# A change to a kernel

A Trainium2 kernel in raw Bass. Each change is traced through the code before it is run; then its result is given, and at the end why.

## The inputs

From the reference program:

~~~python
D_MODEL = 1024
BATCH = 1
SEQ = 256
DEPTH = 1
GDN_HEADS = 4
GDN_HEAD_DIM = 128
MLSTM_HEADS = 4
MLSTM_HEAD_DIM = 128
GDN_W = GDN_HEADS * GDN_HEAD_DIM
MLSTM_W = MLSTM_HEADS * MLSTM_HEAD_DIM
CONV_WIDTH = 4
GDN_CHUNK = 64
MLSTM_CHUNK = 64
PROJ_SIZES = (3 * GDN_W, GDN_W, GDN_HEADS, GDN_HEADS,
              2 * MLSTM_W, MLSTM_W, MLSTM_W, MLSTM_HEADS, MLSTM_HEADS)
PROJ_DIM = sum(PROJ_SIZES)
MEM_TOKENS = 256
XA_HEADS = 4
XA_HEAD_DIM = D_MODEL // XA_HEADS
PEER_HEADS = 8
PEER_N_KEYS = 128
PEER_N_EXPERTS = PEER_N_KEYS * PEER_N_KEYS
PEER_TOPK = 16
PEER_HALF = 128
PEER_QUERY_DIM = 2 * PEER_HALF
PEER_BLOCK = 128
NORM_EPS = 1e-6
DEPTH_2 = 2
N_A_LAYERS = DEPTH_2 // 2
N_B_LAYERS = DEPTH_2 - N_A_LAYERS
DN_ALPHA = (2.0 * DEPTH_2) ** 0.25
DN_BETA = (8.0 * DEPTH_2) ** -0.25
LN_EPS = 1e-5
FFN_DIM = int(math.ceil(8 * D_MODEL / 3 / 256)) * 256
SGU_HIDDEN = 4 * D_MODEL
SGU_HALF = SGU_HIDDEN // 2
SGU_GROUPS = 8
SGU_GROUP_DIM = SGU_HALF // SGU_GROUPS
def setup_inputs(seed=0):
    out = dict(first_inputs(seed))
    for name, value in second_inputs(seed + 1).items():
        if name != "x":
            out[name + "_2"] = value
    return out
def setup_inputs(seed=0):
    import zlib
    import numpy as np
    out = dict(_drawn_inputs(seed))
    spreads = {}
    factors = {'norm_mix_w': 5.847,
     'gdn_norm_w': 8.0,
     'mlstm_i_bias': 23.307,
     'mlstm_norm_w': 54.413,
     'norm_xa_w': 8.0,
     'norm_mem_w': 8.0,
     'norm_ffn_w': 64.0,
     'norm_final_w': 24.575,
     'rel_table_2': 3.962,
     'sgu_ln_g_2': 8.0,
     'sgu_ln_b_2': 51.489,
     'sgu_b_s_2': 4.709,
     'cmp_b1_2': 24.497}
    for name, (base, spread) in spreads.items():
        noise = np.random.default_rng([zlib.crc32(name.encode()), seed]).standard_normal(out[name].shape)
        drawn = base * np.exp(spread * noise) if base else spread * noise
        out[name] = jnp.asarray(drawn.astype(out[name].dtype))
    for name, factor in factors.items():
        out[name] = (out[name] * factor).astype(out[name].dtype)
    return out
~~~

## The kernel

This version passes the check below. Parts that the changes do not touch are left out, as marked.

~~~python
from contextlib import ExitStack, contextmanager
import numpy as np
import concourse.bass as bass
from concourse import mybir
F32 = mybir.dt.float32
U32 = mybir.dt.uint32
F32R = mybir.dt.float32r
ALU = mybir.AluOpType
ACT = mybir.ActivationFunctionType
AX_X = mybir.AxisListType.X
P = 128
D = 1024
SEQ = 256
TILES = SEQ // P
DC = D // P
COLS = 256
SLOT = DC * COLS
RING = 3
BUFFERS = 3
# ... lines 20 to 23 left out
HD = 128
CHUNK = 64
NCHUNK = SEQ // CHUNK
GW = HEADS * HD
PAIRS = HEADS * TILES
PEER_HEADS = 8
# ... lines 30 to 33 left out
SGU_HALF = 2048
# ... lines 35 to 63 left out
        ends = np.arange(NCMP)[None, :] * CMP_STRIDE + CMP_LEN - 1
# ... lines 65 to 79 left out
class Signals:
    def __init__(self, nc, ctx, size):
        self.pools = [[ctx.enter_context(nc.semaphore(f"stage_{'even' if n == 0 else 'odd'}_{m}"))
                       for m in range(size)] for n in range(2)]
        self.stage = 0
        self.taken = 0
    def new(self):
        self.taken += 1
        return self.pools[self.stage % 2][self.taken - 1]
    def next_stage(self):
        self.stage += 1
        self.taken = 0
# ... lines 92 to 95 left out
class Weights:
    def __init__(self, ring, loaded, used):
        self.ring, self.loaded, self.used = ring, loaded, used
        self.segments = []
        self.count = 0
        self.issued = 0
        self.taken = 0
        self.hold = 1 << 30
# ... lines 104 to 111 left out
    def slot(self, g):
        return self.ring[:, g % RING, :]
    def panel(self, g):
        return self.ring[:, g % RING, :].rearrange("p (c n) -> p c n", c=DC)
    def rows(self, g):
        return self.ring[:, g % RING, :].rearrange("p (r n) -> p r n", r=2)
    def _one(self, sp, g, source, unit, turn):
        r = g % RING
        if g >= RING:
            sp.wait_ge(self.used[r], turn)
        src = source(unit)
# ... lines 123 to 125 left out
        sp.dma_start(dst, src).then_inc(self.loaded[r], 16)
    def issue(self, sp, end):
        end = min(end, self.count)
        while self.issued < end:
            g = self.issued
            start, units, sources = [s for s in self.segments if s[0] <= g][-1]
            per = len(sources)
            body = RING // per
            u, k = divmod(g - start, per)
            last = min(start + units * per, end)
            turns = (last - g) // RING
            if k == 0 and per == RING and turns >= 3 and g >= RING:
                with sp.Fori(0, turns) as i:
                    for b in range(body):
                        for kk in range(per):
                            at = g + b * per + kk
                            self._one(sp, at, sources[kk], u + b + body * i, at // RING + i)
                self.issued += turns * RING
            else:
                self._one(sp, g, sources[k], u, g // RING)
                self.issued += 1
class Split:
    def __init__(self, k, ctx, name, shape):
        self.hi = k.sb(ctx, name + "_hi", shape, F32R)
        self.lo = k.sb(ctx, name + "_lo", shape, F32R)
    def at(self, *index):
        return self.hi[index], self.lo[index]
# ... lines 153 to 162 stand in the diff
            act.wait_ge(self.eaten, n - BUFFERS + 1 + per * i)
        for half in range(2):
# ... lines 165 to 174 stand in the diff
    def ready(self, pe, n, i=0, per=0):
        g = self.g0 + n
        pe.wait_ge(self.k.w.used[g % RING], g // RING + per // RING * i + 1)
    def panel(self, n):
        return [self.parts[:, n % BUFFERS, q, :].rearrange("p (c n) -> p c n", c=DC) for q in range(2)]
    def rows(self, n):
# ... lines 181 to 186 stand in the diff
    pe.matmul(out, lh, rl, start=False, stop=False)
    return pe.matmul(out, ll, rh, start=False, stop=stop)
def split_high(act, dst, src, scale=1.0):
    return act.activation(dst, src, ACT.Copy, scale=scale)
def split_low(dve, dst, src, hi, scale=1.0):
    return dve.scalar_tensor_tensor(dst, src, scale, hi.bitcast(F32), ALU.mult, ALU.subtract)
class Program:
# ... lines 194 to 199 stand in the diff
        used = [ctx.enter_context(nc.semaphore(f"slot_used_{r}")) for r in range(RING)]
        self.w = Weights(ring, loaded, used)
        self.x = self.sb(ctx, "x_natural", [P, TILES, D])
        self.xT = Split(self, ctx, "x_transposed", [P, DC, SEQ])
        self.ident = self.sb(ctx, "ident", [P, P])
        self.ones = self.sb(ctx, "ones", [P, P])
        self.cols = self.sb(ctx, "parameter_columns", [P, 120])
        self.eps = self.sb(ctx, "epsilons", [P, 2])
        self.stored = ctx.enter_context(nc.semaphore("output_stored"))
        self.expert_landed = [ctx.enter_context(nc.semaphore(f"expert_rows_landed_{n}")) for n in range(6)]
        self.bias_stored = ctx.enter_context(nc.semaphore("bias_rows_stored"))
        self.bias_spread = ctx.enter_context(nc.semaphore("bias_spread"))
        self.boot = ctx.enter_context(nc.semaphore("booted"))
        self.psum = ctx.enter_context(nc.psum_tensor("banks", [P, 8, 512], F32))
    def sb(self, ctx, name, shape, dt=F32):
        self.names[name] = self.names.get(name, 0) + 1
        if self.names[name] > 1:
            name = f"{name}_{self.names[name]}"
        return ctx.enter_context(self.nc.sbuf_tensor(name, shape, dt))
    def dump(self, name, src):
        if name in self.dumps:
            with self.stage() as block:
                done = self.sig.new()
# ... lines 223 to 238 left out
def use_slot(pe, k, g, turn=None):
    pe.wait_ge(k.w.loaded[g % RING], 16 * ((g // RING if turn is None else turn) + 1))
def used_slot(engine, k, g, turn=None):
    engine.wait_ge(k.w.used[g % RING], (g // RING if turn is None else turn) + 1)
# ... lines 243 to 253 left out
def load_parameters(k):
    a = k.a
    rows = [(a["norm_mix_w"][0], DC), (a["norm_xa_w"][0], DC), (a["norm_mem_w"][0], DC), (a["norm_ffn_w"][0], DC)]
    at = 0
    with ExitStack() as ctx, k.stage() as block:
# ... lines 259 to 268 left out
        def _(act):
            n = 0
            for v, chunks in rows:
# ... lines 272 to 281 left out
        def _(pe):
            pe.wait_ge(landed, 48)
            pe.wait_ge(rows_landed, 16 * (len(rows) + 9))
            pe.transpose(k.psum[:, 0, 0:116], raw[0:116, :], k.ident[0:116, 0:116]).then_inc(turned, 1)
        @block.vector
        def _(dve):
            dve.memset(k.eps[:, 0:1], EPS).then_inc(k.boot, 1)
            dve.memset(k.eps[:, 1:2], LN_EPS).then_inc(k.boot, 1)
            dve.wait_ge(turned, 1)
            dve.tensor_copy(k.cols[:, 0:116], k.psum[:, 0, 0:116]).then_inc(k.boot, 1)
        @block.gpsimd
# ... lines 293 to 300 stand in the diff
            ins.then_inc(ready, 1)
def norm_transpose(k, src, dst, col):
    with ExitStack() as ctx, k.stage() as block:
        xn = k.sb(ctx, "normed", [P, TILES, D])
        stat = k.sb(ctx, "row_stats", [P, 3, TILES])
        turned = k.sb(ctx, "normed_T", [P, 4, 4, P])
        squares, rooted, recip, normed, banks, weighted, high, written = (k.sig.new() for _ in range(8))
# ... lines 308 to 311 left out
        def _(act):
            for i in range(TILES):
                act.activation(xn[:, i, :], src[:, i, :], ACT.Square, accum_out=stat[:, 0, i:i + 1]).then_inc(squares, 1)
            act.wait_ge(squares, TILES)
            act.activation(stat[:, 1, :], stat[:, 0, :], ACT.Sqrt, bias=k.eps[:, 0:1], scale=1.0 / D).then_inc(rooted, 1)
            for b in range(4):
                act.wait_ge(weighted, b + 1)
                split_high(act, dst.hi[bank_part(b)], turned[:, b, :, :]).then_inc(high, 1)
        @block.vector
        def _(dve):
            dve.wait_ge(rooted, 1)
            dve.reciprocal(stat[:, 2, :], stat[:, 1, :]).then_inc(recip, 1)
            dve.wait_ge(recip, 1)
            for i in range(TILES):
                dve.tensor_scalar(xn[:, i, :], src[:, i, :], stat[:, 2, i:i + 1], None, ALU.mult).then_inc(normed, 1)
            def low(b):
                dve.wait_ge(high, b + 1)
                split_low(dve, dst.lo[bank_part(b)], turned[:, b, :, :], dst.hi[bank_part(b)]).then_inc(written, 1)
            for b in range(4):
                dve.wait_ge(banks, b + 1)
# ... lines 332 to 337 left out
        def _(pe):
            for i in range(TILES):
                pe.wait_ge(normed, i + 1)
# ... lines 341 to 346 left out
def split_turned(k, first, dst, banks, high, written):
    def highs(act):
        for b in range(4):
            act.wait_ge(banks, b + 1)
            split_high(act, dst.hi[bank_part(b)], bank4(k, first + b)).then_inc(high, 1)
    def lows(dve):
        for b in range(4):
            dve.wait_ge(high, b + 1)
            split_low(dve, dst.lo[bank_part(b)], bank4(k, first + b), dst.hi[bank_part(b)]).then_inc(written, 1)
    return highs, lows
def split_banks(k, first, dst, banks, high, written):
    def highs(act):
        for b in range(4):
            act.wait_ge(banks, b + 1)
            split_high(act, dst.hi[:, 2 * b:2 * b + 2, :], bank2(k, first + b)).then_inc(high, 1)
    def lows(dve):
        for b in range(4):
            dve.wait_ge(high, b + 1)
            split_low(dve, dst.lo[:, 2 * b:2 * b + 2, :], bank2(k, first + b), dst.hi[:, 2 * b:2 * b + 2, :]
                      ).then_inc(written, 1)
    return highs, lows
def transpose_natural(k, src, dst):
    with k.stage() as block:
        banks, high, written = (k.sig.new() for _ in range(3))
        highs, lows = split_turned(k, 0, dst, banks, high, written)
# ... lines 372 to 387 left out
def panels(k, items, small=None, along=None):
    g0 = k.w.take(len(items))
    by_act = [m for m, it in enumerate(items) if it[3] is not None or m % 2 == 1]
    by_dve = [m for m in range(len(items)) if m not in by_act]
    with ExitStack() as ctx, k.stage() as block:
# ... lines 393 to 434 left out
        def _(act):
# ... lines 436 to 442 left out
            if small:
                act.wait_ge(narrow_landed, 16 * len(views))
                split_high(act, narrows.hi[:, :, :], narrow[:, :, :]).then_inc(narrow_high, 1)
            for m in range(len(items)):
                if m + BUFFERS < len(items):
                    split.high(act, m + BUFFERS)
                if m in by_act:
                    func, scale = items[m][3], items[m][4]
                    split.finished(act, m)
                    act.activation(items[m][2], bank2(k, m % 6), func or ACT.Copy, scale=scale).then_inc(act_read, 1)
# ... lines 453 to 457 left out
            if small:
                act.wait_ge(narrow_done, 1)
                act.activation(small_dest, k.psum[:, 6, 0:TILES * width].rearrange("p (i n) -> p i n", i=TILES),
                               small_func or ACT.Copy).then_inc(act_read, 1)
        @block.vector
        def _(dve):
# ... lines 464 to 470 left out
            if small:
                dve.wait_ge(narrow_high, 1)
                split_low(dve, narrows.lo[:, :, :], narrow[:, :, :], narrows.hi[:, :, :]).then_inc(narrow_low, 1)
# ... lines 474 to 485 left out
def rows_product(k, aT, slots, finish):
    g0 = k.w.take(slots)
# ... lines 488 to 513 left out
def down(pe, k, aT, w, start, stop):
    for i in range(TILES):
        own = slice(i * P, (i + 1) * P)
        for half in range(2):
            cols = slice(half * 512, (half + 1) * 512)
# ... lines 519 to 532 left out
def copy_to(k, dst):
    def finish(ctx, block, done):
# ... lines 535 to 538 left out
        def take_act(act):
            done(act)
            act.activation(dst[:, 1, :], accumulated(k, 1), ACT.Copy).then_inc(copied, 1)
        return take_act, take_dve
    return finish
class Convolution:
    def __init__(self, k, padded, out, items):
        self.k, self.padded, self.out, self.items = k, padded, out, items
    def begin(self):
# ... lines 548 to 575 left out
def normalise_and_gate(k, s):
    with ExitStack() as ctx, k.stage() as block:
        sq = k.sb(ctx, "qk_squares", [P, 8, SEQ])
# ... lines 579 to 592 left out
        def _(pool):
            k.sig.clear_other(pool)
            pool.tensor_tensor(sq[:, 0:4, :], s.conv[:, 0:4, :], s.conv[:, 0:4, :], ALU.mult).then_inc(squared, 1)
            pool.tensor_scalar(s.conv[:, 16:20, :], s.conv[:, 16:20, :], HD ** -0.5, None, ALU.mult).then_inc(scaled, 1)
        @block.scalar
        def _(act):
            act.activation(sq[:, 4:8, :], s.conv[:, 4:8, :], ACT.Square).then_inc(squared, 1)
            for b in range(4):
                act.wait_ge(sums, b + 1)
                act.activation(root[:, 2 * b:2 * b + 2, :], bank2(k, b), ACT.Sqrt, bias=k.eps[:, 0:1]).then_inc(rooted, 1)
            act.wait_ge(gstep, 3)
            act.activation(g[:, 2, :, :], g[:, 1, :, :], ACT.Exp, scale=-1.0).then_inc(expd, 1)
            act.activation(row[:, 1, :], row[:, 1, :], ACT.Exp).then_inc(expd, 1)
            act.wait_ge(expd, 2)
            act.activation(g[:, 3, :, :], g[:, 2, :, :], ACT.Ln, bias=1.0).then_inc(logs, 1)
            act.activation(s.beta[:, :, :], s.gates[:, :, 4:8], ACT.Sigmoid).then_inc(logs, 1)
            for n in (1, 3, 5):
                act.wait_ge(turned, n + 1)
                b = [4, 5, 6, 7, 0, 1][n]
                act.activation(s.natural[:, 4 * n:4 * n + 4, :], k.psum[:, b, :].rearrange("p (a n) -> p a n", a=4),
                               ACT.Copy).then_inc(copied, 1)
        @block.tensor
        def _(pe):
            for b in range(4):
                pe.wait_ge(squared, 2)
                pe.matmul(k.psum[:, b, :], k.ones[:, :], sq[:, 2 * b:2 * b + 2, :], start=True, stop=True).then_inc(sums, 1)
# ... lines 619 to 633 left out
        def _(dve):
            dve.wait_ge(gates_landed, 64)
            dve.tensor_tensor(g[:, 0, :, 0:4], s.gates[:, :, 0:4], over_middle(row[:, 0, :], TILES), ALU.add).then_inc(gstep, 1)
            dve.scalar_tensor_tensor(g[:, 0, :, 4:8], s.gates[:, :, 12:16], -1.0, over_middle(row[:, 3, :], TILES),
                                     ALU.mult, ALU.subtract).then_inc(gstep, 1)
# ... lines 639 to 674 left out
def gdn_prepare(k, s):
    gc = s.run[:, 0, 0, :]
    with ExitStack() as ctx, k.stage() as block:
        def mats(name):
            return k.sb(ctx, name, [P, PAIRS, P])
        diag, low, up, rowexp, A, Y, W, X = (mats(n) for n in
# ... lines 681 to 833 left out
def mlstm_prepare(k, s):
    b, bl_own = s.run[:, 1, 0, :], s.run[:, 1, 1, :]
    bl_all = s.total[:, 1, :]
    with ExitStack() as ctx, k.stage() as block:
        def mats(name):
            return k.sb(ctx, name, [P, PAIRS, P])
        diag, work = mats("row_diagonal"), mats("row_work")
# ... lines 841 to 1008 left out
def mixer_output(k, s, mixed):
    with ExitStack() as ctx, k.stage() as block:
        gain = k.sb(ctx, "head_gains", [P, HD + GW])
        sq = k.sb(ctx, "output_squares", [P, 2 * PAIRS, HD])
# ... lines 1013 to 1057 left out
class MixerState:
    def __init__(self, k, ctx):
        def sb(name, shape):
            return k.sb(ctx, name, shape)
        self.consts = sb("constants_sb", [P, NCONST, P])
        self.conv = sb("convolved_T", [P, 20, SEQ])
        self.z = sb("gdn_z", [P, TILES, GW])
        self.mv = sb("mlstm_v", [P, TILES, GW])
        self.mo = sb("mlstm_o", [P, TILES, GW])
        self.gates = sb("gates", [P, TILES, 16])
        self.beta = sb("beta", [P, TILES, HEADS])
        self.log_i = sb("log_i", [P, TILES, HEADS])
        self.logs = sb("log_alpha_f", [P, TILES, 2, HEADS])
        self.run = sb("running_logs", [P, 2, 2, PAIRS])
        self.total = sb("chunk_totals", [P, 2, HEADS * NCHUNK])
        self.glast = sb("chunk_decays", [P, 2, HEADS * NCHUNK])
        self.emt = sb("exp_minus_m", [P, PAIRS])
# ... lines 1075 to 1113 left out
def attend_memory(k, qT, kT, v):
    DH = D // HEADS
    scale = DH ** -0.5
    with ExitStack() as ctx, k.stage() as block:
# ... lines 1118 to 1120 left out
        scored, maxed, negated, expd, recip, scaled, turned, copied, mixed, high, written = (k.sig.new() for _ in range(11))
        highs, lows = split_banks(k, 0, k.xT, mixed, high, written)
# ... lines 1123 to 1164 left out
        def _(act):
            for e in range(PAIRS):
                h, i = e // 2, e % 2
                act.wait_ge(negated, h + 1)
                act.activation(prob[:, e, :], k.psum[:, h, i * SEQ:(i + 1) * SEQ], ACT.Exp, bias=c[:, 1, e:e + 1],
                               scale=scale, accum_out=c[:, 2, e:e + 1]).then_inc(expd, 1)
# ... lines 1171 to 1191 left out
def pick_experts(k, picksT, iota):
    g0 = k.w.take(PEER_HEADS)
    with ExitStack() as ctx, k.stage() as block:
# ... lines 1195 to 1271 left out
        def _(act):
            def queries(m):
                split.finished(act, m)
                act.activation(qT[:, 2 * m:2 * m + 2, :], bank2(k, m % 4), ACT.Copy).then_inc(q_copied, 1)
            def scores(h):
# ... lines 1277 to 1279 left out
                act.activation(score[h % 2][:, :, :], k.psum[:, 4 + h % 2, :].rearrange("p (a n) -> p a n", a=4),
                               ACT.Copy).then_inc(score_copied, 1)
# ... lines 1282 to 1284 left out
            for b in range(4):
                act.wait_ge(keys_turned, b + 1)
                act.activation(keysT[:, 4 * b:4 * b + 4, :], k.psum[:, 4 + b, :].rearrange("p (a n) -> p a n", a=4),
                               ACT.Copy).then_inc(keys_copied, 1)
# ... lines 1289 to 1298 left out
            act.activation(picksT[:, 0:2, :], bank2(k, 6), ACT.Copy).then_inc(copied, 1)
# ... lines 1300 to 1308 left out
        def _(dve):
# ... lines 1310 to 1361 left out
            rows = best[:, :, :, :].rearrange("p i h n -> p (i h) n")
# ... lines 1363 to 1373 left out
def scatter_gates(k, picksT, iota, gates, loads):
    GROUP = 4
    BANKS = 4
    TURN = BANKS * GROUP
    with ExitStack() as ctx, k.stage() as block:
        rows = [k.sb(ctx, f"row_onehot_{b}", [P, GROUP, P]) for b in range(BANKS)]
        cols = [k.sb(ctx, f"column_onehot_{b}", [P, GROUP, P]) for b in range(BANKS)]
# ... lines 1381 to 1386 left out
        def hits(dve, t, b):
            for which, dst, count in ((0, rows[b], rows_hit), (1, cols[b], cols_ready)):
                dve.tensor_tensor(dst[:, :, :], over_middle(iota, GROUP),
                                  over_last(picksT[:, which, bass.ds(t, GROUP)], P), ALU.is_equal).then_inc(count, 1)
# ... lines 1391 to 1423 left out
        def _(act):
            with act.Fori(0, turns) as i:
                for b in range(BANKS):
                    act.wait_ge(made, BANKS * i + b + 1)
                    act.activation(gates[:, bass.ds(TURN * i + GROUP * b, GROUP), :],
                                   k.psum[:, b, :].rearrange("p (a n) -> p a n", a=GROUP), ACT.Copy).then_inc(emptied, 1)
class ExpertLoads:
    def __init__(self, k):
        self.k = k
        self.tables = [k.a[n][0].rearrange("(i j) d -> i j d", j=KEYS) for n in ("peer_u", "peer_v")]
        self.sixths = k.w.ring[:, :, :].rearrange("p r (f n) -> p (r f) n", f=2)
        self.u_turned = self.v_split = None
# ... lines 1436 to 1448 left out
def every_expert(k, gates, loads):
# ... lines 1450 to 1452 left out
    with ExitStack() as ctx, k.stage() as block:
# ... lines 1454 to 1517 left out
        def _(act):
            def u(m, i):
                if m >= 1:
                    act.wait_ge(products, m + TURN * i)
                for half in range(2):
                    src, c = u_half(m, half)
                    act.wait_ge(turned, 2 * m + half + 1 + 2 * TURN * i)
                    split_high(act, uT.hi[:, c, :], src).then_inc(u_high, 1)
# ... lines 1526 to 1555 left out
        def _(dve):
            def u(m, i):
                for half in range(2):
                    src, c = u_half(m, half)
                    dve.wait_ge(u_high, 2 * m + half + 1 + 2 * TURN * i)
                    split_low(dve, uT.lo[:, c, :], src, uT.hi[:, c, :]).then_inc(u_low, 1)
# ... lines 1562 to 1590 left out
def final_norm(k, rows):
    with ExitStack() as ctx, k.stage() as block:
        gain = k.sb(ctx, "final_gain", [P, D])
        sq = k.sb(ctx, "final_squares", [P, TILES, D])
        stat = k.sb(ctx, "final_stats", [P, 3, TILES])
        table = k.sb(ctx, "relative_table", [33, NH])
        onehot = k.sb(ctx, "bucket_onehot", [33, DISTS])
        landed, squares, rooted, vs, table_landed, future, made, copied = (k.sig.new() for _ in range(8))
        @block.sync
        def _(sp):
            sp.dma_start(gain[:, :], k.a["norm_final_w"].partition_broadcast(P)).then_inc(landed, 16)
# ... lines 1602 to 1610 left out
        def _(act):
            for i in range(TILES):
                act.activation(sq[:, i, :], k.x[:, i, :], ACT.Square, accum_out=stat[:, 0, i:i + 1]).then_inc(squares, 1)
            act.wait_ge(squares, TILES)
            act.activation(stat[:, 1, :], stat[:, 0, :], ACT.Sqrt, bias=k.eps[:, 0:1], scale=1.0 / D).then_inc(rooted, 1)
            act.wait_ge(made, 1)
            act.activation(rows[:, :], k.psum[0:NH, 0, :], ACT.Copy).then_inc(copied, 1)
        @block.vector
        def _(dve):
# ... lines 1620 to 1622 left out
            link(dve.reciprocal(stat[:, 2, :], stat[:, 1, :]))
            dve.wait_ge(landed, 16)
            for i in range(TILES):
                link(dve.scalar_tensor_tensor(k.x[:, i, :], k.x[:, i, :], stat[:, 2, i:i + 1], gain[:, :], ALU.mult, ALU.mult))
        k.idle_pool(block)
def load_gains(k, sp, gains, landed, which):
# ... lines 1629 to 1683 stand in the diff
    turns = (UNITS - 1) // TURN
    assert UNITS == 1 + TURN * turns and PER % RING == 0 and PER % BUFFERS == 0
    g0 = k.w.take(3 * UNITS)
    with ExitStack() as ctx, k.stage() as block:
        split = Splitter(k, ctx, g0)
        act_out = k.sb(ctx, "silu", [P, 2, 2, SEQ])
        hidden = Split(k, ctx, "hidden", [P, 2, 2, SEQ])
        gains_landed, silus, gated, highs, lows = (k.sig.new() for _ in range(5))
        def first(u, n):
            return n if u == 0 else 3 * u - 1 + n
        def last(u):
            return 3 * u + 4 if u < UNITS - 1 else 3 * UNITS - 1
        @block.sync
        def _(sp):
            load_gains(k, sp, gains, gains_landed, which)
            k.stream(sp)
            sp.wait_ge(gains_landed, 32)
        def up(pe, u, i):
            for n in range(2):
                if u >= 2:
                    pe.wait_ge((silus, gated)[n], u - 1 + TURN * i)
                split.ready(pe, first(u, n), i, PER)
                wh, wl = split.panel(first(u, n))
# ... lines 1707 to 1712 left out
        def down_unit(pe, u, i):
            split.ready(pe, last(u), i, PER)
            wh, wl = split.rows(last(u))
            pe.wait_ge(lows, u + 1 + TURN * i)
# ... lines 1717 to 1735 left out
        def _(act):
# ... lines 1737 to 1741 left out
            def high(u, i):
                act.wait_ge(gated, u + 1 + TURN * i)
                if u >= 2:
                    split.finished(act, last(u - 2), i, PER)
                split_high(act, hidden.hi[:, u % 2, :, :], act_out[:, u % 2, :, :]).then_inc(highs, 1)
# ... lines 1747 to 1759 left out
        def _(dve):
            def gate(u, i):
                split.finished(dve, first(u, 1), i, PER)
                dve.wait_ge(silus, u + 1 + TURN * i)
                if u >= 2:
                    dve.wait_ge(lows, u - 1 + TURN * i)
                out = act_out[:, u % 2, :, :]
                dve.scalar_tensor_tensor(out, out, 0.5, bank2(k, 5 + 2 * (u % 2)), ALU.mult, ALU.mult).then_inc(gated, 1)
            def low(u, i):
                dve.wait_ge(highs, u + 1 + TURN * i)
                split_low(dve, hidden.lo[:, u % 2, :, :], act_out[:, u % 2, :, :], hidden.hi[:, u % 2, :, :]).then_inc(lows, 1)
            def unit(u, i):
                split.low(dve, first(u, 0) + 1, i, PER)
                split.low(dve, first(u, 0) + 2, i, PER)
                split.low(dve, first(u, 0) + 3, i, PER)
                gate(u, i)
                low(u, i)
            split.low(dve, 0)
            split.low(dve, 1)
            split.low(dve, 2)
            gate(0, 0)
            low(0, 0)
            run(dve, unit)
        @block.gpsimd
        def _(pool):
            k.sig.clear_other(pool)
# ... lines 1786 to 1792 stand in the diff
        def take_act(act):
            load_gains(k, act, gains, landed, which)
            act.wait_ge(landed, 32)
        return take_act, (lambda dve: None)
    return finish
def spatial_gating(k, gains):
    with ExitStack() as ctx:
        mixedT = Split(k, ctx, "sgu_mixed_T", [P, 16, SEQ])
        with ExitStack() as inner:
            gatedT = k.sb(inner, "sgu_u_T", [P, 16, SEQ])
            v = k.sb(inner, "sgu_v", [P, TILES, SGU_HALF])
# ... lines 1804 to 1817 stand in the diff
        (self.landed, self.summed, self.negated, self.squared, self.rooted, self.recip, self.shift, self.scaled,
         self.gained, self.normed) = (self.k.sig.new() for _ in range(10))
    def load(self, sp):
        for n, name in enumerate(("sgu_ln_g_2", "sgu_ln_b_2")):
            sp.dma_start(self.gb[:, n, :], self.k.a[name][0].partition_broadcast(P)).then_inc(self.landed, 16)
    def dve(self, dve, m, result):
        v, stat, gb, step = self.v, self.stat, self.gb, m - self.first
        if step in (0, 1):
            i = step
            if i == 0:
                result(SGU_HALF // COLS - 1)
            dve.tensor_reduce(stat[:, 0, i:i + 1], v[:, i, :], AX_X, ALU.add).then_inc(self.summed, 1)
            dve.wait_ge(self.summed, i + 1)
            dve.tensor_scalar(stat[:, 1, i:i + 1], stat[:, 0, i:i + 1], -1.0 / SGU_HALF, None, ALU.mult
                              ).then_inc(self.negated, 1)
        if step == 3:
            dve.wait_ge(self.rooted, 1)
            dve.reciprocal(stat[:, 4, :], stat[:, 3, :]).then_inc(self.recip, 1)
            dve.wait_ge(self.recip, 1)
            dve.tensor_tensor(stat[:, 5, :], stat[:, 1, :], stat[:, 4, :], ALU.mult).then_inc(self.shift, 1)
        if step in (5, 6):
# ... lines 1839 to 1841 left out
            dve.tensor_tensor(v[:, i, :], v[:, i, :], gb[:, 0, :], ALU.mult).then_inc(self.gained, 1)
            dve.wait_ge(self.gained, i + 1)
            dve.tensor_tensor(v[:, i, :], v[:, i, :], gb[:, 1, :], ALU.add).then_inc(self.normed, 1)
    def act(self, act, m):
        v, stat, step = self.v, self.stat, m - self.first
        if step in (0, 1):
# ... lines 1848 to 1851 left out
            act.activation(self.sq[:, :], v[:, i, :], ACT.Square, bias=stat[:, 1, i:i + 1],
                           accum_out=stat[:, 2, i:i + 1]).then_inc(self.squared, 1)
        if step == 2:
            act.wait_ge(self.squared, 2)
            act.activation(stat[:, 3, :], stat[:, 2, :], ACT.Sqrt, bias=self.k.eps[:, 1:2],
                           scale=1.0 / SGU_HALF).then_inc(self.rooted, 1)
        if step in (4, 5):
            i = step - 4
# ... lines 1860 to 1872 stand in the diff
        def _(sp):
            sp.dma_start(ws[:, :, :], a["sgu_w_s_2"][0].rearrange("g t s -> t g s")).then_inc(ws_landed, 16)
            sp.dma_start(causal[:, :], a["constants"][:, C_CAUSAL_T * P:(C_CAUSAL_T + 1) * P]).then_inc(ws_landed, 16)
            sp.dma_start(bs[:, :, :].rearrange("p g t -> p (g t)"),
                         a["sgu_b_s_2"][0].rearrange("g t -> (g t)").partition_broadcast(P)).then_inc(ws_landed, 16)
            k.stream(sp)
# ... lines 1879 to 1894 left out
        def _(act):
            for g in range(SGU_GROUPS):
                act.wait_ge(gated, g + 1)
                split_high(act, mixedT.hi[:, 2 * g:2 * g + 2, :], gatedT[:, 2 * g:2 * g + 2, :]).then_inc(high, 1)
        @block.vector
        def _(dve):
            dve.wait_ge(ws_landed, 48)
            for b in range(2):
                dve.wait_ge(turned, b + 1)
                dve.tensor_tensor(wsT[:, 4 * b:4 * b + 4, :], k.psum[:, b, :].rearrange("p (a n) -> p a n", a=4),
                                  over_middle(causal[:, :], 4), ALU.mult).then_inc(masked, 1)
            def low_of(g):
# ... lines 1907 to 1913 stand in the diff
                dve.tensor_tensor(part, k.psum[:, g, :].rearrange("p (a n) -> p a n", a=4), over_middle(bs[:, g, :], 4),
                                  ALU.add).then_inc(biased, 1)
                dve.wait_ge(biased, g + 1)
                dst = gatedT[:, 2 * g:2 * g + 2, :]
                dve.tensor_tensor(dst, dst, part.rearrange("p (a b) n -> p a (b n)", a=2), ALU.mult).then_inc(gated, 1)
                if g >= 1:
# ... lines 1920 to 1922 left out
class SharedKV:
    def __init__(self, k, ctx):
        self.k_sel = k.sb(ctx, "k_sel_T", [P, KVG, SEQ])
        self.k_win = k.sb(ctx, "k_win_T", [P, KVG, SEQ])
        self.v_sel = k.sb(ctx, "v_sel", [P, TILES, KVG * HDIM])
        self.v_win = k.sb(ctx, "v_win", [P, TILES, KVG * HDIM])
        self.k_cmp = k.sb(ctx, "k_cmp_T", [P, KVG, 16])
        self.v_cmp = k.sb(ctx, "v_cmp", [16, KVG, HDIM])
        self.bias = k.sb(ctx, "position_bias", [P, NH, BIAS_W])
# ... lines 1932 to 1938 left out
def compress(k, s, raw):
    J = CMP_LEN // 2
    g0 = k.w.take(4)
    GN = KVG * NCMP
    with ExitStack() as ctx, k.stage() as block:
# ... lines 1944 to 1950 left out
        half = [slice(0, HDIM), slice(HDIM, P)]
        @block.sync
        def _(sp):
# ... lines 1954 to 1958 left out
            sp.dma_start(s.bias[:, :, :], view).then_inc(k.bias_spread, 16)
        @block.vector
        def _(dve):
# ... lines 1962 to 1975 left out
            for which, dst in ((2, s.k_sel), (3, s.k_win)):
                for g in range(KVG):
                    for h in range(2):
                        dve.tensor_copy(dst[half[h], g, :], raw[which][half[g % 2], g // 2, :]).then_inc(copied, 1)
# ... lines 1980 to 1987 left out
        def _(pe):
            pe.wait_ge(landed, 32)
            pe.transpose(k.psum[:, 7, 0:2 * J], pe_rows[:, :], k.ident[0:2 * J, 0:2 * J]).then_inc(pe_turned, 1)
            for n in range(2):
# ... lines 1992 to 1994 left out
                for c in range(2):
                    for j in range(J):
# ... lines 1997 to 1999 left out
                        if c == 1 and j % DC == DC - 1:
                            ins.then_inc(k.w.used[(g0 + 2 * n + j // DC) % RING], 1)
# ... lines 2002 to 2013 left out
        def _(act):
            for n in range(2):
                used_slot(act, k, g0 + 2 * n + 1)
                for c in range(2):
                    act.activation(hid[:, n, c, :], k.psum[:, 2 * n + c, 0:GN], ACT.Gelu,
                                   bias=k.cols[:, COL_B1 + 2 * n + c:COL_B1 + 2 * n + c + 1]).then_inc(gelud, 1)
# ... lines 2020 to 2030 left out
def attend(k, s, qT, gates):
    A, B = SEQ // 2, SEQ
    with ExitStack() as ctx, k.stage() as block:
        masks = k.sb(ctx, "cmp_masks", [P, 2, 16])
        first = [k.sb(ctx, f"scores_first_{b}", [P, 2, A]) for b in range(3)]
# ... lines 2036 to 2041 left out
        landed, scored, biased, negmax, expd, vs, weighed, turned, copied, outs, high, written = \
            (k.sig.new() for _ in range(12))
        def parts(h):
# ... lines 2045 to 2122 left out
        def head(dve, h, last):
# ... lines 2124 to 2146 left out
            dve.tensor_reduce(c[b][:, 0, 0, 1:3], first[b][:, :, :], AX_X, ALU.max, negate=True).then_inc(negmax, 1)
# ... lines 2148 to 2153 left out
        def _(dve):
            def output(j):
                dve.wait_ge(high, j + 1)
                split_low(dve, k.xT.lo[:, j, :], k.psum[:, 6 + j % 2, 0:SEQ], k.xT.hi[:, j, :]).then_inc(written, 1)
# ... lines 2158 to 2170 left out
        def _(act):
            def exps(h):
                b = h % 3
                for i, scored_of, done in ((1, second, 1), (0, first, 2)):
                    act.wait_ge(negmax, 3 * h + done)
                    for branch in range(2):
                        act.activation(scored_of[b][:, branch, :], scored_of[b][:, branch, :], ACT.Exp,
                                       bias=c[b][:, 0, i, branch + 1:branch + 2], accum_out=c[b][:, 1, i, branch + 1:branch + 2])
                act.wait_ge(negmax, 3 * h + 3)
                for i in range(TILES):
                    ins = act.activation(cs[b][:, i, 0:NCMP], cs[b][:, i, 0:NCMP], ACT.Exp, bias=c[b][:, 0, i, 0:1])
                ins.then_inc(expd, 1)
            def copy(h):
# ... lines 2184 to 2187 left out
                act.activation(pT[:, :, :, :].rearrange("p a i n -> p (a i n)"), k.psum[:, 4, :], ACT.Copy).then_inc(copied, 1)
                act.activation(flat(pT_last[:, :, :]), k.psum[:, 5, 0:B], ACT.Copy).then_inc(copied, 1)
                act.activation(cT[0:NCMP, :], k.psum[0:NCMP, 5, B:2 * B], ACT.Copy).then_inc(copied, 1)
            def output(j):
                act.wait_ge(outs, 2 * (j + 1))
                split_high(act, k.xT.hi[:, j, :], k.psum[:, 6 + j % 2, 0:SEQ]).then_inc(high, 1)
# ... lines 2194 to 2196 left out
                if n < NH:
                    exps(n)
                if n >= 5 and n % 2 == 1:
                    output((n - 5) // 2)
            output(NH // 2 - 1)
        k.idle_pool(block)
# ... lines 2203 to 2208 stand in the diff
        transpose_natural(k, k.x, k.xT)
        swiglu(k, gains, 0, rows)
        k.dump("h0", k.x)
        spatial_gating(k, gains)
        k.dump("h1", k.x)
        swiglu(k, gains, 2)
        k.dump("h2", k.x)
        s = SharedKV(k, ctx)
        shared_kv(k, s)
        swiglu(k, gains, 3)
# ... lines 2219 to 2225 stand in the diff
def row_slots(w, first=0):
    v = w.rearrange("(u r p) n -> u p r n", r=2, p=P)
    return lambda u: v[u, :, :, first:first + D]
def plan_weights(k):
    a, w = k.a, k.w
    w_in = a["w_in"][0]
    for first, n in ((0, 6), (1536, 2), (2056, 4), (3080, 2), (3592, 2)):
        w.add(n, column_panels(w_in, first))
# ... lines 2234 to 2236 left out
    w.add(4, row_slots(a["xa_wkv"][0], D))
    w.add(4, row_slots(a["xa_wo"][0]))
    w.add(8, column_panels(a["peer_wq"][0]))
    def ffn(layer, which):
        w2 = a["ffn_w2_2"][layer, which].rearrange("(u r p) n -> u p r n", r=2, p=P)
        w1, w3 = (column_panels(a[n][layer, which]) for n in ("ffn_w1_2", "ffn_w3_2"))
# ... lines 2243 to 2247 left out
    w.add(8, column_panels(a["sgu_w_in_2"][0], SGU_HALF))
# ... lines 2249 to 2254 left out
        w.add(2, lambda u, v=v: v[u])
# ... lines 2256 to 2304 left out
def store_output(k):
    with k.stage() as block:
        stored = k.stored
        @block.sync
        def _(sp):
            sp.dma_start(k.a["out"][0].rearrange("(i p) d -> p i d", p=P), k.x[:, :, :]).then_inc(stored, 16)
            sp.wait_ge(stored, 16)
        k.idle_pool(block)
def build(nc, a, until=99, dumps=None):
    with ExitStack() as ctx:
# ... lines 2315 to 2318 left out
        mixer(k)
        k.dump("x1", k.x)
        if until >= 2:
            cross_attention(k)
            k.dump("x2", k.x)
        if until >= 3:
# ... lines 2325 to 2331 stand in the diff
          "ln_g_2", "ln_b_2", "ffn_w1_2", "ffn_w3_2", "ffn_w2_2", "sgu_w_in_2", "sgu_ln_g_2", "sgu_ln_b_2",
          "sgu_w_s_2", "sgu_b_s_2", "sgu_w_out_2", "kv_w_2", "cmp_pe_2", "cmp_w1_2", "cmp_b1_2", "cmp_w2_2",
          "nsa_w_qg_2", "nsa_w_o_2"]
def kernel(**inputs):
    import concourse.bacc as bacc
    from concourse.bass_utils import run_bass_kernel_spmd
# ... lines 2338 to 2343 left out
    a["out"] = nc.dram_tensor("out_x", (1, SEQ, D), F32, kind="ExternalOutput").ap()
# ... lines 2345 to 2348 left out
~~~

## The check

Each version is built for the chip and then run in the instruction-level simulator with its race detector on. The run must end, and the outputs must be finite and agree with the reference within bounds. A version can fail by a data race, a semaphore race, a deadlock, NaN or inf, wrong values, a read of memory that it has not written, or a refusal by the build. The simulator fills memory that was never written with NaN and refuses most reads of bytes that still belong to an earlier tile. The race detector takes semaphore waits and drains, with what follows from them, as order. Queue order serves between TensorE's matmuls and transposes, except in the row-tile case below; on another engine it does not order a compute instruction's write after an earlier compute instruction's read, whatever the distance. It also counts as data races, when nothing orders them, two engines on one PSUM bank and 32-partition quadrant, reads included; two matmuls from different row tiles of one tiling mode into one bank and quadrant; and two Pool instructions in which different Q7 cores both read or both write the same 16 partitions, the cores being counted from each operand's start partition. A wait on an engine's compute instruction covers its earlier compute instructions. Most reads of SBUF or PSUM bytes last written under another tensor's name are refused, padding included.

## Change 1, to the kernel above

~~~diff
--- before.py
+++ after.py
@@ -153,10 +153,15 @@
 class Splitter:
     def __init__(self, k, ctx, g0):
         self.k, self.g0 = k, g0
-        self.parts = k.sb(ctx, "split_slots", [P, BUFFERS, 2, SLOT], F32R)
+        self.parts = k.split_parts
+        if self.parts is None:
+            self.parts = k.sb(ctx, "split_slots", [P, BUFFERS, 2, SLOT], F32R)
+        self.begun = 1 if k.begun == g0 else 0
         self.high_done = k.sig.new()
         self.eaten = k.sig.new()
     def high(self, act, n, i=0, per=0):
+        if n < self.begun:
+            return
         g, b = self.g0 + n, n % BUFFERS
         act.wait_ge(self.k.w.loaded[g % RING], 16 * (g // RING + per // RING * i + 1))
         if n >= BUFFERS:
@@ -165,10 +170,12 @@
             p = slice(half * SLOT // 2, (half + 1) * SLOT // 2)
             act.activation(self.parts[:, b, 0, p], self.k.w.slot(g)[:, p], ACT.Copy).then_inc(self.high_done, 1)
     def low(self, dve, n, i=0, per=0):
+        if n < self.begun:
+            return
         g, b = self.g0 + n, n % BUFFERS
         for half in range(2):
             p = slice(half * SLOT // 2, (half + 1) * SLOT // 2)
-            dve.wait_ge(self.high_done, 2 * n + half + 1 + 2 * per * i)
+            dve.wait_ge(self.high_done, 2 * (n - self.begun) + half + 1 + 2 * per * i)
             ins = dve.tensor_tensor(self.parts[:, b, 1, p], self.k.w.slot(g)[:, p], self.parts[:, b, 0, p].bitcast(F32),
                                     ALU.subtract)
         ins.then_inc(self.k.w.used[g % RING], 1)
@@ -181,6 +188,22 @@
         return [self.parts[:, n % BUFFERS, q, :].rearrange("p (r n) -> p r n", r=2) for q in range(2)]
     def finished(self, engine, n, i=0, per=0):
         engine.wait_ge(self.eaten, n + 1 + per * i)
+class Beginning:
+    def __init__(self, k):
+        self.k, self.g = k, k.w.taken
+        k.begun = self.g
+        self.high_done = k.sig.new()
+    def high(self, act, half):
+        k, p = self.k, slice(half * SLOT // 2, (half + 1) * SLOT // 2)
+        act.wait_ge(k.w.loaded[self.g % RING], 16 * (self.g // RING + 1))
+        act.activation(k.split_parts[:, 0, 0, p], k.w.slot(self.g)[:, p], ACT.Copy).then_inc(self.high_done, 1)
+    def low(self, dve, half):
+        k, p = self.k, slice(half * SLOT // 2, (half + 1) * SLOT // 2)
+        dve.wait_ge(self.high_done, half + 1)
+        ins = dve.tensor_tensor(k.split_parts[:, 0, 1, p], k.w.slot(self.g)[:, p], k.split_parts[:, 0, 0, p].bitcast(F32),
+                                ALU.subtract)
+        if half == 1:
+            ins.then_inc(k.w.used[self.g % RING], 1)
 def passes(pe, out, left, right, start, stop):
     (lh, ll), (rh, rl) = left, right
     pe.matmul(out, lh, rh, start=start, stop=False)
@@ -194,6 +217,8 @@
     def __init__(self, nc, ctx, a):
         self.nc, self.ctx, self.a = nc, ctx, a
         self.names = {}
+        self.split_parts = None
+        self.begun = None
         self.sig = Signals(nc, ctx, 36)
         ring = self.sb(ctx, "ring", [P, RING, SLOT])
         loaded = [ctx.enter_context(nc.semaphore(f"slot_loaded_{r}")) for r in range(RING)]
@@ -293,8 +318,10 @@
         def _(pool):
             k.sig.clear_other(pool)
 COL_MIX, COL_XA, COL_MEM, COL_FFN, COL_CONV, COL_B1 = 0, 8, 16, 24, 32, 112
-def turn_chunks(pe, k, src, tile, ready, first=0):
+def turn_chunks(pe, k, src, tile, ready, first=0, normed=None):
     for c in range(DC):
+        if normed is not None and c % 4 == 0:
+            pe.wait_ge(normed, 2 * tile + c // 4 + 1)
         ins = pe.transpose(k.psum[:, first + 2 * tile + c // 4, c % 4 * P:(c % 4 + 1) * P], src[:, c * P:(c + 1) * P],
                            k.ident[:, :])
         if c % 4 == 3:
@@ -1629,55 +1656,85 @@
     layer, n = divmod(which, 3)
     sp.dma_start(gains[:, 0, :], k.a["ln_g_2"][layer, n].partition_broadcast(P)).then_inc(landed, 16)
     sp.dma_start(gains[:, 1, :], k.a["ln_b_2"][layer, n].partition_broadcast(P)).then_inc(landed, 16)
-def post_norm(k, gains):
+def post_norm(k, gains, last=False):
     with ExitStack() as ctx, k.stage() as block:
         sq = k.sb(ctx, "centred_squares", [P, TILES, D])
-        stat = k.sb(ctx, "norm_stats", [P, 6, TILES])
+        stat = k.sb(ctx, "norm_stats", [P, 7, TILES])
         summed, negated, squared, rooted, recip, shift, scaled, gained, normed, banks, high, written = \
             (k.sig.new() for _ in range(12))
         highs, lows = split_turned(k, 4, k.xT, banks, high, written)
+        begin = None if last else Beginning(k)
+        halves = [slice(n * D // 2, (n + 1) * D // 2) for n in range(2)]
         @block.sync
         def _(sp):
             k.stream(sp)
+            if last:
+                for i in range(TILES):
+                    sp.wait_ge(normed, 2 * i + 2)
+                    sp.dma_start(k.a["out"][0][i * P:(i + 1) * P, :], k.x[:, i, :]).then_inc(k.stored, 16)
+                sp.wait_ge(k.stored, 16 * TILES)
         @block.vector
         def _(dve):
-            for i in range(TILES):
+            def mean(i):
                 dve.scalar_tensor_tensor(k.x[:, i, :], k.x[:, i, :], DN_ALPHA, accumulated(k, i), ALU.mult, ALU.add,
                                          accum_out=stat[:, 0, i:i + 1]).then_inc(summed, 1)
                 dve.wait_ge(summed, i + 1)
                 dve.tensor_scalar(stat[:, 1, i:i + 1], stat[:, 0, i:i + 1], -1.0 / D, None, ALU.mult).then_inc(negated, 1)
-            for i in range(TILES):
+            def scale(i):
                 dve.wait_ge(rooted, i + 1)
                 dve.reciprocal(stat[:, 4, i:i + 1], stat[:, 3, i:i + 1]).then_inc(recip, 1)
                 dve.wait_ge(recip, i + 1)
                 dve.tensor_tensor(stat[:, 5, i:i + 1], stat[:, 1, i:i + 1], stat[:, 4, i:i + 1], ALU.mult).then_inc(shift, 1)
-            for i in range(TILES):
+            def gain(i):
                 dve.wait_ge(scaled, i + 1)
                 dve.tensor_tensor(k.x[:, i, :], sq[:, i, :], gains[:, 0, :], ALU.mult).then_inc(gained, 1)
+            def bias(i):
                 dve.wait_ge(gained, i + 1)
-                dve.tensor_tensor(k.x[:, i, :], k.x[:, i, :], gains[:, 1, :], ALU.add).then_inc(normed, 1)
-            lows(dve)
+                for cols in halves:
+                    dve.tensor_tensor(k.x[:, i, cols], k.x[:, i, cols], gains[:, 1, cols], ALU.add).then_inc(normed, 1)
+            mean(0)
+            mean(1)
+            scale(0)
+            if begin:
+                begin.low(dve, 0)
+            gain(0)
+            scale(1)
+            bias(0)
+            gain(1)
+            bias(1)
+            if begin:
+                begin.low(dve, 1)
+                lows(dve)
         @block.scalar
         def _(act):
-            for i in range(TILES):
+            def squares(i):
                 act.wait_ge(negated, i + 1)
                 act.activation(sq[:, i, :], k.x[:, i, :], ACT.Square, bias=stat[:, 1, i:i + 1],
                                accum_out=stat[:, 2, i:i + 1]).then_inc(squared, 1)
                 act.wait_ge(squared, i + 1)
                 act.activation(stat[:, 3, i:i + 1], stat[:, 2, i:i + 1], ACT.Sqrt, bias=k.eps[:, 1:2],
                                scale=1.0 / D).then_inc(rooted, 1)
-            for i in range(TILES):
+            def scaling(i):
                 act.wait_ge(shift, i + 1)
                 act.activation(sq[:, i, :], k.x[:, i, :], ACT.Identity, bias=stat[:, 5, i:i + 1],
                                scale=stat[:, 4, i:i + 1]).then_inc(scaled, 1)
-            highs(act)
+            act.activation(stat[:, 6, 0:1], k.eps[:, 1:2], ACT.Sqrt)
+            if begin:
+                begin.high(act, 0)
+            squares(0)
+            scaling(0)
+            squares(1)
+            scaling(1)
+            if begin:
+                begin.high(act, 1)
+                highs(act)
         @block.tensor
         def _(pe):
-            for i in range(TILES):
-                pe.wait_ge(normed, i + 1)
-                turn_chunks(pe, k, k.x[:, i, :], i, banks, 4)
+            if not last:
+                for i in range(TILES):
+                    turn_chunks(pe, k, k.x[:, i, :], i, banks, 4, normed)
         k.idle_pool(block)
-def swiglu(k, gains, which, rows=None):
+def swiglu(k, gains, which, rows=None, last=False):
     UNITS = FFN_DIM // COLS
     TURN = 2
     PER = 3 * TURN
@@ -1786,7 +1843,7 @@
             if rows is not None:
                 pool.dma_start(k.a["bias_rows"].rearrange("p h x -> h p x"),
                                rows[:, :].unsqueeze(1).broadcast_to([NH, P, DISTS])).then_inc(k.bias_stored, 16)
-    post_norm(k, gains)
+    post_norm(k, gains, last)
 def gains_only(k, gains, which):
     def finish(ctx, block, done):
         landed = k.sig.new()
@@ -1804,14 +1861,14 @@
             gb = k.sb(inner, "sgu_gain_bias", [P, 2, SGU_HALF])
             panels(k, [("N", k.xT, v[:, :, n * COLS:(n + 1) * COLS], ACT.Gelu, 1.0) for n in range(8)]
                    + [("T", k.xT, gatedT[:, 2 * n:2 * n + 2, :], ACT.Gelu, 1.0) for n in range(8)],
-                   along=GateNorm(k, inner, v, gb))
-            mix_tokens(k, v, gatedT, mixedT)
+                   along=GateNorm(k, inner, v, gb, mixedT))
+            mix_tokens(k, v, gatedT, mixedT, gb)
         rows_product(k, mixedT, 8, gains_only(k, gains, 1))
     post_norm(k, gains)
 class GateNorm:
-    def __init__(self, k, ctx, v, gb):
+    def __init__(self, k, ctx, v, gb, unused):
         self.k, self.v, self.gb = k, v, gb
-        self.sq = k.sb(ctx, "sgu_centred_squares", [P, SGU_HALF])
+        self.sq = unused.hi[:, 0:SGU_HALF // SEQ, :].rearrange("p c t -> p (c t)")
         self.stat = k.sb(ctx, "sgu_stats", [P, 6, TILES])
         self.first = SGU_HALF // COLS + 1
     def begin(self):
@@ -1860,13 +1917,12 @@
             act.wait_ge(self.shift, 1)
             act.activation(v[:, i, :], v[:, i, :], ACT.Identity, bias=stat[:, 5, i:i + 1],
                            scale=stat[:, 4, i:i + 1]).then_inc(self.scaled, 1)
-def mix_tokens(k, v, gatedT, mixedT):
+def mix_tokens(k, v, gatedT, mixedT, scratch):
     with ExitStack() as ctx, k.stage() as block:
         ws = k.sb(ctx, "sgu_ws", [P, SGU_GROUPS, P])
         wsT = k.sb(ctx, "sgu_ws_T", [P, SGU_GROUPS, P])
         bs = k.sb(ctx, "sgu_bias", [P, SGU_GROUPS, P])
         causal = k.sb(ctx, "sgu_causal", [P, P])
-        sq = k.sb(ctx, "sgu_squares", [P, TILES, SGU_HALF])
         ws_landed, turned, masked, mixed, biased, gated, high, low = (k.sig.new() for _ in range(8))
         a = k.a
         @block.sync
@@ -1907,7 +1963,7 @@
                 dve.wait_ge(high, g + 1)
                 own = slice(2 * g, 2 * g + 2)
                 split_low(dve, mixedT.lo[:, own, :], gatedT[:, own, :], mixedT.hi[:, own, :]).then_inc(low, 1)
-            work = sq[:, :, :].rearrange("p i (c n) -> p (i c) n", n=P)
+            work = scratch[:, :, :].rearrange("p i (c n) -> p (i c) n", n=P)
             for g in range(SGU_GROUPS):
                 dve.wait_ge(mixed, g + 1)
                 part = work[:, 4 * g:4 * g + 4, :]
@@ -2203,6 +2259,7 @@
 def second_block(k):
     with ExitStack() as ctx:
         gains = k.sb(ctx, "norm_gain_bias", [P, 2, D])
+        k.split_parts = k.sb(ctx, "split_slots", [P, BUFFERS, 2, SLOT], F32R)
         rows = k.sb(ctx, "bias_by_distance", [NH, DISTS])
         final_norm(k, rows)
         k.dump("x3", k.x)
@@ -2219,7 +2276,7 @@
         k.dump("h3", k.x)
         sparse_attention(k, s, gains)
         k.dump("h4", k.x)
-        swiglu(k, gains, 5)
+        swiglu(k, gains, 5, last=True)
 def column_panels(w, first=0):
     v = w.rearrange("(c p) n -> p c n", p=P)
     return lambda u: v[:, :, bass.ds(first + COLS * u, COLS)]
@@ -2325,7 +2382,8 @@
             peer(k)
         if until >= 4:
             second_block(k)
-        store_output(k)
+        if until < 4:
+            store_output(k)
 _NAMES = ["x", "mem", "norm_mix_w", "w_in", "gdn_conv_w", "gdn_a_log", "gdn_dt_bias", "gdn_norm_w", "mlstm_conv_w",
           "mlstm_i_bias", "mlstm_f_bias", "mlstm_norm_w", "w_out", "norm_xa_w", "norm_mem_w", "xa_wq", "xa_wkv",
           "xa_wo", "norm_ffn_w", "peer_wq", "peer_sub_keys", "peer_u", "peer_v", "norm_final_w", "rel_table_2",
~~~

### Trace

**1. Hunks in order.**
- `Splitter` takes `k.split_parts` if set. It skips n=0 when `k.begun == g0`, and the `high_done` count is shifted by `begun`.
- New `Beginning` splits weight g = `w.taken` into buffer 0 and increments `used[g % RING]`.
- `turn_chunks` can wait on `normed` per half row.
- `post_norm` is reordered, gets stat row 6, bias in halves, and under `last` stores x to `out` on `k.stored` and skips the transposes.
- `swiglu` gets a parameter `last=False` and ends in `post_norm(k, gains, last)`.
- `GateNorm.sq` becomes a view of `mixedT.hi`, and `mix_tokens` scratch becomes `gb`.
- `second_block` allocates `split_parts` (48 KiB). The last swiglu gets `last=True`, and `store_output` runs only for `until < 4`.

**2. Splitter counts.** Do the shifted counts agree? With begun=1, n=0 gives no increments. For n=1, `high` makes 1 and 2, and `low` waits 2*(1-1)+half+1 = 1, 2. For n=3 the waits are 5 and 6, after highs of n=1,2,3. In a swiglu loop with PER=6, each trip adds 12 highs, and the wait adds `2 * per * i` = 12. They agree. Buffer 0 is refilled at n=3 after `eaten` >= 1, which PE still gives for n=0.

**3. Beginning.** ACT waits `loaded`, writes halves of buffer 0 hi, and makes `high_done` 1 then 2. DVE waits `half + 1`, writes lo, and increments `used` once after the second half. DVE's wait for 2 also covers ACT's reads of the slot, so a reload that waits on `used` is ordered. `ready` in the next Splitter waits for the same value g//RING+1. Whether `k.stream` has issued g by then lies in left-out lines.

**4. DVE and ACT interleave.** Is there a circular wait? DVE runs mean 0, mean 1, scale(0) (rooted 1), gain(0) (scaled 1), scale(1) (rooted 2), bias(0), gain(1) (scaled 2), bias(1). ACT runs squares(0), scaling(0) (shift 1), squares(1) (negated 2), scaling(1) (shift 2). Each wait is fed by something already passed. ACT's read of x[0] in scaling(0) precedes `scaled` 1, so gain(0) may write it. bias(i) waits `gained`. `normed` reaches 2i+1 and 2i+2, and chunks 0..3 are columns 0..511. PE's wait `2 * tile + c // 4 + 1` matches. The dummy Sqrt reads the written `eps` and fills stat[:, 6, 0:1], which nobody reads.

**5. Space in mix_tokens.** ring 24576, x 8192, xT 16384, ident and ones 1024, cols and eps 488 make 50664. gains 8192 and split_parts 49152 make 108008. mixedT 32768, gatedT, v and gb 49152 make 189928. ws, wsT and bs 12288 and causal 512 make 202728, plus rows, whose DISTS is unprinted (512 columns of PSUM are copied into it, so 2048): 204776. The Trainium skill's SBUF page gives about 208 KiB usable, 212992 bytes, so this stage fits. Sums for `attend` and `compress` need left-out lines.

**6. Aliased scratch.** mixedT.hi[:, 0:8, :] is 8*256 = 2048 columns, the size of the old sq. It receives ACT's Square output and is not read as such; its F32R dtype is one that ACT already writes in `split_high`. gb is [P, 2, 2048], equal to the old [P, TILES, SGU_HALF], and its last reads are in the panels stage. The stage-end ordering is in left-out lines.

**7. The value of `last` in swiglu.** What does the final `post_norm(k, gains, last)` receive? The signature is `def swiglu(k, gains, which, rows=None, last=False):`. In the same function body stands the unchanged

`def last(u):`
`    return 3 * u + 4 if u < UNITS - 1 else 3 * UNITS - 1`

A `def` inside a `with` binds a local of swiglu, so it replaces the parameter. `post_norm(k, gains, last)` stands at function level, after that binding. It therefore passes a function object, which is truthy whatever the caller gave. All the swiglu calls (0, 2, 3 and 5) take the `last` path; `spatial_gating` calls `post_norm(k, gains)` and does not.

**8. Consequence in values.** In swiglu 0, `begin = None`, `if not last:` is false, and neither `highs` nor `lows` runs. `k.xT` keeps the transposed x from `transpose_natural`, made before this swiglu. `spatial_gating` then multiplies `sgu_w_in_2` by `k.xT`, which is the old activation, not the normalised one. The same happens after 2 and after 3. The data are written and finite, so no NaN follows. The result differs from the reference on every schedule.

**9. Consequence for k.stored.** The semaphore is persistent and is never reset in printed lines.
- swiglu 0: two DMAs of x to `out` bring it 0 to 32, and `sp.wait_ge(k.stored, 16 * TILES)` = 32 truly waits.
- swiglu 2: two DMAs are issued after `normed` 2 and 4. The wait for 32 is already met by the old count, so nothing waits for 64.
- swiglu 3: its `mean(0)` writes `k.x[:, 0, :]` on DVE, and no printed wait stands for the swiglu 2 DMA's read of those bytes. Its stores also write the same `out` rows as the unwaited swiglu 2 stores.
- swiglu 5: the same again, and the end of the kernel has no wait for its own stores.

**10. Does anything else order these DMAs?** They sit on SP's queue before later weight loads whose `loaded` counts are waited. The Trainium skill's DMA page says that completion is not FIFO per issuing engine and that two DMAs through the same engine are not ordered; only the full completion semaphore orders them. Whether a later load's count closes it is left open here. An engine drain at stage end is in left-out lines, and issue completion on SP would not be data completion. The x read against the DVE write is likely an unordered pair, as are the two `out` writes.

**11. Last hunks.** With the intended True only at call 5, `stored` would have started at 0 and the wait for 32 would have been right. `out[0][i * P:(i + 1) * P, :]` matches the old `(i p)` layout. The fault is the rebinding alone.

**12. Weighing.** Two results follow from the shadowed name: stale `k.xT`, seen only when outputs are compared, and unwaited stores from swiglu 2 onward, met while the simulator runs, when swiglu 3 rewrites x and `out`. The forecast is a data race reported first, between the swiglu 2 store of `k.x` and the next writer. If the detector accepts some unseen order for those DMAs, wrong values would follow with certainty.

Verdict before the run: it fails with a data race (chance of passing: 2 in 100).

### Result

The version failed with a semaphore race.

~~~text
SemaphoreRace: The program ends on core 0 but no engine of the core is ordered after these semaphore increments. Wait for each on core 0 before the program ends (a plain Pool drain also waits for Pool's own DMAs):
  semaphore $178 output_stored: SP (I-14875) (incremented it to 112), SP (I-14877) (incremented it to 128)
~~~

## Trying a fix

Step 7 names the rebinding and step 9 its count. Four `swiglu` calls store two tiles each, so `output_stored` ends at 8 * 16 = 128; the SP increments to 112 and 128 are the final pair, which `sp.wait_ge(k.stored, 16 * TILES)`, met at 32, does not cover.

~~~diff
--- before.py
+++ after.py
@@ -1735,5 +1735,5 @@
                     turn_chunks(pe, k, k.x[:, i, :], i, banks, 4, normed)
         k.idle_pool(block)
-def swiglu(k, gains, which, rows=None, last=False):
+def swiglu(k, gains, which, rows=None, closing=False):
     UNITS = FFN_DIM // COLS
     TURN = 2
@@ -1844,5 +1844,5 @@
                 pool.dma_start(k.a["bias_rows"].rearrange("p h x -> h p x"),
                                rows[:, :].unsqueeze(1).broadcast_to([NH, P, DISTS])).then_inc(k.bias_stored, 16)
-    post_norm(k, gains, last)
+    post_norm(k, gains, closing)
 def gains_only(k, gains, which):
     def finish(ctx, block, done):
@@ -2277,5 +2277,5 @@
         sparse_attention(k, s, gains)
         k.dump("h4", k.x)
-        swiglu(k, gains, 5, last=True)
+        swiglu(k, gains, 5, closing=True)
 def column_panels(w, first=0):
     v = w.rearrange("(c p) n -> p c n", p=P)
~~~

With its own name the flag reaches `post_norm` unshadowed. Only call 5 stores, so `output_stored` goes to 32 and the wait covers both increments; calls 0, 2 and 3 fill `k.xT` again. New is `Beginning` after those three calls: each following stage must start a `Splitter` at that weight, which for shared_kv and sparse_attention rests on left-out lines. Likely it holds, since the first failure shows the same path running after `spatial_gating`. Chance of passing: 88 in 100.

The patched version passed the check.

The run confirms that the renamed flag removes the fault; the patched version was not run on a chip. The patch cures it and gives up no part of the change: only call 5 stores, and `sp.wait_ge(k.stored, 16 * TILES)` is then exact. The forecast's "Likely it holds" guessed at left-out stages that follow `Beginning`; the run met no fault there. The passing check also includes the values. No other printed place needs mending.

## Why change 1 failed

The rule comes from the message: before the program ends, some engine of the core must be ordered after each DMA's semaphore increment. Before the change, `store_output` ended the program with one DMA and `sp.wait_ge(stored, 16)`, an exact wait. The change drops that call for `until >= 4` and relies on the wait in `post_norm`, which is exact only if a single call stores.

A chip could be harmed too. The Trainium skill's DMA page says that only the full count shows that the data landed, so the program could end before `out` is complete.

The trace in hindsight. Steps 7 and 9 reached the cause, including "the end of the kernel has no wait for its own stores". Step 12 went wrong in ranking "a data race reported first" above it. Step 10 had left the order of the earlier stores open, because stage-end code is not shown, yet called them "an unordered pair". The message names neither the `k.x` pair nor the `out` pair. It lists only the increments to 112 and 128, so it gives no support to step 9's "nothing waits for 64" as a fault of its own. Step 12's fallback, wrong values if the detector accepts those DMAs, was wrong too: it left out the semaphore race that was reported.

The missing wait after the final stores needs no later access, and its count stands in printed lines, so it was the firmer ground for the forecast. Step 12 folded it into the unwaited stores "from swiglu 2 onward".

Step 8's second fault, stale `k.xT`, stands in the code, though the failing run did not report it. The patched version does not have it: calls 0, 2 and 3 leave `closing` at False and so run `highs` and `lows`. Step 5's listed items add up to 204776, but it leaves out `sgu_stats`, which `GateNorm` allocates in `inner` and which is still held in `mix_tokens`: 6 × 2 × 4 = 48 bytes more, 204824, still below 212992.

To carry over. When a flag parameter is added to a long function, check its body for anything that rebinds the name, an inner `def` included. When that flag controls DMAs on a persistent semaphore, multiply the increments over all calls and compare the total with the last wait before the program ends.
